# A change to a kernel

A Trainium2 kernel in raw Bass. Each change is traced through the code before it is run; then its result is given, and at the end why.

## The inputs

From the reference program:

~~~python
D_MODEL = 1024
BATCH = 1
SEQ = 512
DEPTH = 2
BLOCK_Q = 128
EPS = 1e-6
NEG_INF = -1e30
ROPE_THETA = 10000.0
MLA_HEADS = 8
MLA_Q_RANK = 256
MLA_KV_RANK = 128
MLA_NOPE = 64
MLA_ROPE = 32
MLA_QK = MLA_NOPE + MLA_ROPE
MLA_V = 64
SB_HEADS = 8
SB_DIM = 64
SB_WIDTH = SB_HEADS * SB_DIM
FOX_HEADS = 16
FOX_DIM = 64
FOX_WIDTH = FOX_HEADS * FOX_DIM
D_FF = ((8 * D_MODEL // 3 + 255) // 256) * 256
EVEN_IN = MLA_Q_RANK + MLA_KV_RANK + MLA_ROPE + 3 * SB_WIDTH
EVEN_OUT = MLA_HEADS * MLA_V + SB_WIDTH
ODD_IN = 3 * FOX_WIDTH + FOX_HEADS
ODD_OUT = FOX_WIDTH
DEPTH_2 = 1
N_MEM = 256
MLSTM_HEADS = 4
MLSTM_HEAD_DIM = D_MODEL // MLSTM_HEADS
MLSTM_DIM = MLSTM_HEADS * MLSTM_HEAD_DIM
MLSTM_CHUNK = 128
CONV_WIDTH = 4
SGU_GROUPS = 8
SGU_GROUP_DIM = D_MODEL // SGU_GROUPS
SGU_DIM = SGU_GROUPS * SGU_GROUP_DIM
SGU_CHUNK = 128
N_BRANCH = 2
IN_WIDTHS = (2 * MLSTM_DIM, MLSTM_DIM, MLSTM_DIM, MLSTM_HEADS, MLSTM_HEADS, SGU_DIM, SGU_DIM, N_BRANCH * D_MODEL)
def setup_inputs(seed=0):
    out = dict(first_inputs(seed))
    for name, value in second_inputs(seed + 1).items():
        if name != "x":
            out[name + "_2"] = value
    return out
def setup_inputs(seed=0):
    import zlib
    import numpy as np
    out = dict(_drawn_inputs(seed))
    spreads = {}
    factors = {'l0_mla_q_a_norm': 3.482,
     'l0_mla_q_norm': 2.677,
     'l0_mla_k_norm': 2.927,
     'norm_mix_g_2': 4.083,
     'b_gate_2': 8.0,
     'conv_b_2': 35.214,
     'mh_norm_g_2': 8.0,
     'sgu_norm_g_2': 5.923,
     'b_s_2': 5.2,
     'norm_x_g_2': 8.0,
     'norm_mem_g_2': 8.0,
     'norm_moe_g_2': 3.078,
     'b_rg_2': 29.988,
     'b_re_2': 19.912,
     'norm_f_g_2': 7.947}
    for name, (base, spread) in spreads.items():
        noise = np.random.default_rng([zlib.crc32(name.encode()), seed]).standard_normal(out[name].shape)
        drawn = base * np.exp(spread * noise) if base else spread * noise
        out[name] = __import__('jax').numpy.asarray(drawn.astype(out[name].dtype))
    for name, factor in factors.items():
        out[name] = (out[name] * factor).astype(out[name].dtype)
    return out
~~~

## The kernel

This version passes the check below. Parts that the changes do not touch are left out, as marked.

~~~python
from contextlib import ExitStack
import numpy as np
import concourse.bass as bass
from concourse import mybir
F32 = mybir.dt.float32
I32 = mybir.dt.int32
F32R = mybir.dt.float32r
U32 = mybir.dt.uint32
ALU = mybir.AluOpType
ACT = mybir.ActivationFunctionType
AX = mybir.AxisListType.X
P = 128
S = 512
NT = S // P
# ... lines 15 to 23 left out
MP = 1024
NMB = 6
# ... lines 26 to 29 left out
MH = 8
# ... lines 31 to 48 left out
class Pair:
    def __init__(self, high, low):
        self.h, self.l, self.high_f = high, low, high.bitcast(F32)
    def __getitem__(self, at):
        return Pair(self.h[at], self.l[at])
# ... lines 54 to 68 left out
def kernel_body(nc, I, out):
# ... lines 70 to 72 left out
    def sb(name, shape, dt=F32):
        return ctx.enter_context(nc.sbuf_tensor(name, shape, dt))
    def sem(name):
        return ctx.enter_context(nc.semaphore(name))
    with ctx:
        x = sb("x", [P, NT, D])
        def sb_twice(name, shape):
            plain = sb(name, shape)
            at = nc.sbuf_base - 4 * int(np.prod(shape[1:]))
            return plain, nc.alloc_sbuf_tensor_at(name + "_parts", shape, F32R, offset=at)
# ... lines 83 to 116 left out
        def area(base, off, *shape, dt=F32):
            n = int(np.prod(shape))
            assert base + off + n <= free, (off, n, free - base)
            at = (base + off, n, dt == F32R)
            if at not in placed:
                placed[at] = nc.alloc_sbuf_tensor_at(f"area{len(placed)}", [P, n], dt, offset=arena + 4 * (base + off))
            v = placed[at][:, :]
            if len(shape) == 2:
                v = v.rearrange("p (a b) -> p a b", b=shape[1])
            if len(shape) == 3:
                v = v.rearrange("p (a b c) -> p a b c", b=shape[1], c=shape[2])
            return v
        ring = [area(0, i * SLOT, SLOT) for i in range(NS)]
        def work(off, *shape):
            return area(NS * SLOT, off, *shape)
        def parts(high, low, *shape):
            return Pair(*(area(NS * SLOT, off, *shape, dt=F32R) for off in (high, low)))
        def act_parts(low):
            return Pair(actR[:, :, :], area(NS * SLOT, low, KD, S, dt=F32R))
        def moe(off, *shape):
            return area(NS * SLOT + NMB * 2 * MP, off, *shape)
        ps = ctx.enter_context(nc.psum_tensor("ps", [P, NBANK, BANK], F32))
# ... lines 139 to 160 left out
        s_sc, s_mx, s_ex = sem("s_sc"), sem("s_mx"), sem("s_ex")
        s_pt, s_pe = sem("s_pt"), sem("s_pe")
        s_o, s_on = sem("s_o"), sem("s_on")
        s_pr, s_pre = sem("s_pr"), sem("s_pre")
# ... lines 165 to 180 left out
        def stage(pe=None, act=None, dve=None, po=None):
            stages.append((pe, act, dve, po))
# ... lines 183 to 187 left out
        class Weights:
            def __init__(self, loads, kt, n, runs, last=True):
# ... lines 190 to 196 left out
                self.at = len(pieces)
                self.begun = 0
                for i, (k0, k1) in enumerate(self.cuts):
                    b = len(pieces) % 2
                    used = (mm, self.m0 + runs) if last and i == len(self.cuts) - 1 else (pu, use(pu, 1) + 1)
                    pieces.append((raw[:, k0:k1, :], (w_full[slot], 16 * loads_at[slot]),
                                   parts(2 * b * PIECE, (2 * b + 1) * PIECE, k1 - k0, n), used))
                chunks.append((loads, kt, n, len(pieces)))
            def product(self, pe, operands, dst, free):
                for i, (k0, k1) in enumerate(self.cuts):
                    pe.wait_ge(w_lo, self.at + i + 1)
                    for r in range(self.runs):
                        if free and i == 0:
                            free(r)
                        for k in range(k0, k1):
                            a, b = operands(r, pieces[self.at + i][2], k - k0, k)
# ... lines 213 to 221 left out
        def high(eng, p):
            raw, full, w, _ = pieces[p]
# ... lines 224 to 228 left out
            else:
                eng.activation(w.h, raw, ACT.Copy).then_inc(w_hi, 1)
        def low(dve, p):
            raw, _, w, _ = pieces[p]
            dve.wait_ge(w_hi, p + 1)
            dve.tensor_tensor(w.l, raw, w.high_f, ALU.subtract).then_inc(w_lo, 1)
        class Split:
            def __init__(self, jobs):
                self.w = [job.w for job in jobs]
            def pieces(self, j, lo, hi):
                if j < len(self.w):
                    n = len(self.w[j].cuts)
                    yield from range(self.w[j].at + max(lo, self.w[j].begun), self.w[j].at + min(hi, n))
# ... lines 242 to 253 left out
        def ahead(early, w):
            early.append(w)
            w.begun = 1
        def begin(dve, early):
            for w in early:
                high(dve, w.at)
                low(dve, w.at)
        class Groups:
            def __init__(self, n, who):
# ... lines 263 to 267 left out
                for k in self.who:
                    base[k] += 1
                    self.freed.append((sems[k], base[k]))
# ... lines 271 to 295 left out
        def norm_stage(src, dst, gain, tiles, buf, early=None):
# ... lines 297 to 312 left out
            def act(act, ch):
# ... lines 314 to 318 left out
                for t in range(tiles):
                    if not tail:
                        act.wait_ge(rsd, rs0 + t + 1)
                    act.activation(diag[:, t, :], ident[:, :], ACT.Copy, scale=r[:, t:t + 1]).then_inc(xsd, 1)
                for g in range(2 * tiles):
                    act.wait_ge(ev, gr.freed[g][1])
                    act.activation(dst[place(g)].h, tmp[:, g % 4], ACT.Copy).then_inc(ea, 1)
# ... lines 326 to 350 left out
            def dve(dve, ch):
                begin(dve, early_here)
                for g in range(2 * tiles + 1):
                    if g < 2 * tiles:
# ... lines 355 to 358 left out
                        dve.tensor_tensor(tmp[:, g % 4], ps[:, gr.bank(g), :].rearrange("p (k s) -> p k s", k=4),
                                          gains[:, 8 * gain + 4 * h:8 * gain + 4 * h + 4].rearrange(
# ... lines 361 to 386 left out
        def take_act(act, src, dst, scale=1.0):
            act.activation(dst, src, ACT.Copy, scale=scale).then_inc(ea, 1)
        def take_dve(dve, src, dst):
            dve.tensor_copy(dst, src).then_inc(ev, 1)
        def plain_stage(jobs, gr):
            sp_ = Split([job for job, _, _ in jobs])
            def pe(pe, ch):
                for job, _, _ in jobs:
                    job.pe(pe)
            def moves(eng, who):
                sp_.start(eng)
                for j, (job, dst, scale) in enumerate(jobs):
                    sp_.before(eng, j)
                    for r in range(job.tiles):
                        if gr.who[job.g0 + r] == who:
                            job.ready(eng, r)
                            if who == "A":
                                take_act(eng, job.src(r), dst(r), scale)
                            else:
                                eng.tensor_scalar(dst(r), job.src(r), scale, None, ALU.mult).then_inc(ev, 1)
                    sp_.after(eng, j)
            stage(pe, lambda act, ch: moves(act, "A"), lambda dve, ch: moves(dve, "V"))
        def out_stage(src, wts):
# ... lines 410 to 427 left out
            def act(act, ch):
                for g in range(8):
                    act.wait_ge(tr, tr0 + g + 1)
                    act.activation(oT[place(g)].h, ps[:, g, :].rearrange("p (k s) -> p k s", k=4),
                                   ACT.Copy).then_inc(ea, 1)
# ... lines 433 to 441 left out
            tails.append(tail)
# ... lines 443 to 451 left out
            def dve2(dve, ch):
                sp_.start(dve)
                for c, job in enumerate(jobs):
# ... lines 455 to 463 left out
        def ffn(gain, wg, wu, wd):
# ... lines 465 to 469 left out
            norm_stage(x, low_x, gain, NT, work(A0 + 4096, 4 * D), early)
            gr = Groups(2 * FT + 16, "V")
            jobs, g = [], 0
            for c0, c1 in runs:
                for c in range(c0, c1):
                    jobs.append((Cols(gr, g, low_x, S, [(kpc(wg[:, 256 * c:256 * c + 256]), 0),
# ... lines 476 to 480 left out
                for h in range(2):
                    for a, b in ((k0, mid), (mid, k1)):
                        jobs.append((Rows(gr, g, gu[:, a - k0:, :], NT,
# ... lines 484 to 487 left out
            sp_ = Split([job for job, _, _ in jobs])
            si0 = use(mida, FT)
            tail = Tail([gr.freed[jobs[-1][0].g0 + t] for t in range(NT)])
            tails.append(tail)
            first = [0, runs[1][0] * 2]
            def pe(pe, ch):
                last = None
                for job, kind, _ in jobs:
                    if kind == "more" and last != "down":
                        gr.wait_taken(pe, job.g0 - 1)
                    job.pe(pe)
                    last = kind
            def act(act, ch):
                sp_.start(act)
                for j, (job, kind, f0) in enumerate(jobs):
                    sp_.before(act, j)
                    if kind == "up":
                        for q in range(2):
                            f = f0 + q
                            job.ready(act, 2 * q)
                            if f >= 4:
                                act.wait_ge(*(sil_used[f - 4]))
                            act.activation(sil[:, f % 4, :], job.src(2 * q), ACT.Silu).then_inc(mida, 1)
                    sp_.after(act, j)
                tail.act(act)
            sil_used = {}
            for job, kind, f0 in jobs:
                if kind == "up":
                    for q in range(2):
                        sil_used[f0 + q] = gr.freed[job.g0 + 2 * q + 1]
            def dve(dve, ch):
                sp_.start(dve)
                for j, (job, kind, f0) in enumerate(jobs):
                    sp_.before(dve, j)
                    if kind == "up":
                        for q in range(2):
                            f = f0 + q
                            d = gu[:, f - first[f >= first[1]], :]
                            s_ = sil[:, f % 4, :]
                            job.ready(dve, 2 * q + 1)
                            dve.wait_ge(mida, si0 + f + 1)
                            ch(dve.tensor_tensor(s_, s_, job.src(2 * q + 1), ALU.mult))
                            ch(dve.tensor_copy(d.h, s_))
                            dve.tensor_tensor(d.l, s_, d.high_f, ALU.subtract).then_inc(ev, 2)
                    elif kind == "down":
                        if j == len(jobs) - 1:
                            begin(dve, tail.early)
                        for t in range(NT):
                            job.ready(dve, t)
                            xx = x[:, t, f0 * 512:f0 * 512 + 512]
                            dve.tensor_tensor(xx, xx, job.src(t), ALU.add).then_inc(ev, 1)
                    sp_.after(dve, j)
            stage(pe, act, dve, tail.po)
        Pb = work(0, 4, 512)
        PT = work(2048, 2, 512)
        A0 = 4 * PIECE
        def causal(v):
            return (v % NT + 1) * P
        def value_bank(u, dv):
            return ps[:, 5 + u % 2, 0:dv]
        def col(v, u):
            return v[:, u % 8:u % 8 + 1]
        def attention(units, length, scores, values, dv, dst, scale, preps=(), fox=False, mlstm=None):
            sc0, mx0, ex0, pt0, pe0, o0, on0 = (use(s, units) for s in (s_sc, s_mx, s_ex, s_pt, s_pe, s_o, s_on))
            npr = units // NT if mlstm else len(preps)
            pr0, pre0 = use(s_pr, npr), use(s_pre, npr)
# ... lines 554 to 560 stand in the diff
                                pe.wait_ge(s_pre, pre0 + n)
                            for t, b in enumerate(blocks):
                                m = pe.transpose(ps[0:b.shape[1], 7, t * P:t * P + P], b, ident[:, :])
                            m.then_inc(s_pr, 1)
                    if mlstm and v < units and v % NT == 0:
                        if v:
                            pe.wait_ge(s_mx, mx0 + v)
                        exponents(pe, v // NT).then_inc(s_pr, 1)
                    if v < units:
# ... lines 570 to 577 stand in the diff
                        for j in range(length(u) // P):
# ... lines 579 to 586 stand in the diff
                        nb = length(u) // P
                        for j in range(nb):
                            m = pe.matmul(value_bank(u, dv), PT[:, u % 2, j * P:j * P + P], values(u, j),
                                          start=(j == 0), stop=(j == nb - 1))
# ... lines 591 to 596 stand in the diff
                        if u >= 2:
# ... lines 598 to 609 stand in the diff
                        b = col(bi, v)
                        if mlstm:
                            e = E[:, v % 4, 0:L]
                            act.activation(e, e, ACT.Exp, bias=b).then_inc(s_t1, 1)
                            if v >= 8:
                                act.wait_ge(s_on, on0 + v - 7)
                            h, i = divmod(v, NT)
                            act.activation(col(em, v), b, ACT.Exp, bias=CS[:, i, h:h + 1]).then_inc(mida, 1)
                        else:
                            if v >= 4:
                                act.wait_ge(s_pt, pt0 + v - 3)
                            if v >= 8:
                                act.wait_ge(s_on, on0 + v - 7)
                            act.activation(Pb[:, v % 4, 0:L], ps[:, v % 3, 0:L], ACT.Exp, bias=b, scale=scale,
                                           accum_out=col(rs, v)).then_inc(s_ex, 1)
            def dve(dve, ch):
                for v in range(units + 4):
                    if v < units:
                        L = length(v)
                        h, i = divmod(v, NT)
                        m1, b, bank = col(mx, v), col(bi, v), ps[:, v % 3, 0:L]
                        if mlstm:
                            dve.wait_ge(s_pr, pr0 + h + 1)
                            if v >= 4:
                                dve.wait_ge(s_ex, ex0 + v - 3)
                            ch(dve.tensor_tensor_reduce(E[:, v % 4, 0:L], ps[:, 7, 0:L], maskz[:, S - L:S], 1.0, -3e38,
                                                        ALU.add, ALU.max, m1))
                            if v >= 8:
                                dve.wait_ge(mida, t2 + v - 7)
                            dve.tensor_scalar(b, m1, 0.0, -1.0, ALU.max, ALU.mult).then_inc(s_mx, 1)
                        else:
                            dve.wait_ge(s_sc, sc0 + v + 1)
                            if length is causal:
                                ch.mark(dve.tensor_tensor_reduce(bank, bank, maskz[:, S - L:S], 1.0, -3e38,
                                                                 ALU.add, ALU.max, m1))
                            else:
                                ch.mark(dve.tensor_reduce(m1, bank, AX, ALU.max))
                    at_max = ch.n
                    if mlstm and 1 <= v <= units:
                        u = v - 1
                        L = length(u)
                        dve.wait_ge(s_sc, sc0 + u + 1)
                        dve.wait_ge(s_t1, t10 + u + 1)
                        if u >= 4:
                            dve.wait_ge(s_pt, pt0 + u - 3)
                        dve.tensor_tensor_reduce(Pb[:, u % 4, 0:L], ps[:, u % 3, 0:L], E[:, u % 4, 0:L],
                                                 DH ** -0.5, 0.0, ALU.mult, ALU.add, col(rs, u)).then_inc(s_ex, 1)
                    if v >= 4:
                        u = v - 4
                        r, q = col(rinv, u), col(rs, u)
                        dve.wait_ge(s_ex, ex0 + u + 1)
                        if mlstm:
                            dve.wait_ge(mida, t2 + u + 1)
                            ch(dve.scalar_tensor_tensor(out=q, in0=q, scalar=-1.0, in1=q, op0=ALU.mult, op1=ALU.max))
                            ch(dve.tensor_scalar(q, q, col(em, u), None, ALU.max))
                        ch.mark(dve.reciprocal(r, q))
                    at_sum = ch.n
                    if v < units and not mlstm:
                        h, i = divmod(v, NT)
                        m1, b = col(mx, v), col(bi, v)
                        ch.wait(at_max)
                        if fox:
                            ch.mark(dve.tensor_scalar(m1, m1, scale, CS[:, i, h:h + 1], ALU.mult, ALU.subtract))
                            at_max = ch.n
                    if v >= 4:
# ... lines 675 to 679 left out
                    if v < units and not mlstm:
# ... lines 681 to 687 left out
                        else:
                            dve.tensor_scalar(b, m1, -scale, None, ALU.mult).then_inc(s_mx, 1)
# ... lines 690 to 696 left out
        for k, name in enumerate(norm_names):
            v = I[name] if len(I[name].shape) == 1 else I[name][0]
            crows.append((crow[8 * k:8 * k + 8, 0:P], v.rearrange("(k p) -> k p", p=P)))
# ... lines 700 to 704 left out
        for r, name in ((FQ, "l1_fox_q_norm"), (FK, "l1_fox_k_norm")):
            for h in range(2):
                crows.append((crow[r:r + 1, P + 64 * h:P + 64 * h + 64], I[name].rearrange("(k p) -> k p", p=64)))
        def every(v):
            return v.rearrange("(a n) -> a n", a=1).to_broadcast([P, v.shape[0]])
# ... lines 710 to 762 left out
        def softplus_stages(n, cs_cols, extra=None):
# ... lines 764 to 774 left out
            def act(act, ch):
                act.wait_ge(midv, v0 + 1)
                ch(act.activation(a, a, ACT.Exp, scale=-1.0))
# ... lines 778 to 788 left out
            src, dst, scale = cs_cols
# ... lines 790 to 793 left out
            def act2(act, ch):
                act.wait_ge(tr, t0 + 2)
                ch(act.activation(dst, ps[0:n, 1, :], ACT.Copy, scale=scale))
            stage(pe2, act2)
        if on(1):
# ... lines 799 to 828 left out
            def rank_act(act, ch):
# ... lines 830 to 836 left out
                for t in range(NT):
                    act.wait_ge(midv, md1 + t + 1)
                    act.activation(cqT[:, :, t * P:t * P + P].h, ctmp[:, t, :].rearrange("p (k s) -> p k s", k=3),
                                   ACT.Copy).then_inc(ea, 1)
# ... lines 841 to 885 left out
            def up_act(act, ch):
                sp1.start(act)
                sp1.before(act, 0)
                for r in range(0, 8, 2):
                    up_q.ready(act, r)
                    take_act(act, up_q.src(r), QrT[:, r // 2, 0:384])
                for r in range(0, 8, 2):
                    up_kv.ready(act, r)
                    s, k, v = kv_views(r)
                    ch(act.activation(k, s[:, :, 0:NOPE], ACT.Copy))
                    take_act(act, s[:, :, NOPE:P], v)
            def up_dve(dve, ch):
                sp1.start(dve)
                sp1.before(dve, 0)
                for r in range(1, 8, 2):
                    up_q.ready(dve, r)
                    take_dve(dve, up_q.src(r), QrT[:, r // 2, 384:768])
                for r in range(1, 8, 2):
                    up_kv.ready(dve, r)
                    s, k, v = kv_views(r)
                    ch(dve.tensor_copy(k, s[:, :, 0:NOPE]))
                    take_dve(dve, s[:, :, NOPE:P], v)
            stage(up_pe, up_act, up_dve)
            ss1, rs1 = use(ssd, 2), use(rsd, 1)
            def heads(v):
                return v.rearrange("p t (h c) -> p (t h) c", c=QK)
            def head_norm(eng, ch, src, dst, which, stat):
                b = [P, NT * MH, QK]
                ch(eng.tensor_tensor(heads(dst), heads(src), stat.rearrange("p (n o) -> p n o", o=1).to_broadcast(b),
                                     ALU.mult))
                ch(eng.tensor_tensor(heads(dst), heads(dst), qg[:, which:which + 1, :].to_broadcast(b), ALU.mult))
                tmp = (sqq, sqk)[which]
                for t in range(NT):
                    d = dst[:, t, :].rearrange("p (h c) -> p h c", c=QK)
                    r1, r2 = d[:, :, NOPE:NOPE + HALF], d[:, :, NOPE + HALF:QK]
                    cs_, sn = (v[:, t:t + 1, :].to_broadcast([P, MH, HALF]) for v in (ropec, ropes))
                    a = [tmp[:, 8 * q:8 * q + 8, 0:HALF] for q in range(4)]
                    ch.mark(eng.tensor_tensor(a[0], r1, cs_, ALU.mult))
                    ch.mark(eng.tensor_tensor(a[1], r2, sn, ALU.mult))
                    ch.mark(eng.tensor_tensor(a[2], r2, cs_, ALU.mult))
                    ch(eng.tensor_tensor(a[3], r1, sn, ALU.mult))
                    ch.mark(eng.tensor_tensor(r1, a[0], a[1], ALU.subtract))
                    ch(eng.tensor_tensor(r2, a[2], a[3], ALU.add))
            def hn_act(act, ch):
                act.activation(sqq, heads(QrT), ACT.Square).then_inc(ssd, 1)
            def hn_dve(dve, ch):
                for t in range(NT):
                    ch.mark(dve.tensor_copy(
                        Kr[:, t, :].rearrange("p (h c) -> p h c", c=QK)[:, :, NOPE:QK],
                        cq0[:, t:t + 1, QR + KVR:C0].to_broadcast([P, MH, RO])))
                ch.wait()
                dve.wait_ge(ssd, ss1 + 1)
                ch(dve.tensor_reduce(st[:, 0:32], sqq, AX, ALU.add))
                ch(dve.tensor_tensor(sqq, heads(Kr), heads(Kr), ALU.mult))
                dve.tensor_reduce(st[:, 32:64], sqq, AX, ALU.add).then_inc(ssd, 1)
                dve.wait_ge(rsd, rs1 + 1)
                head_norm(dve, ch, QrT, Qr, 0, st[:, 0:32])
            def hn_po(po, ch):
                po.wait_ge(ssd, ss1 + 2)
                ch(po.tensor_scalar(st[:, 0:64], st[:, 0:64], 1.0 / QK, EPS, ALU.mult, ALU.add))
                po.tensor_tensor(st[:, 0:64], st[:, 0:64], nhalf[:, :].to_broadcast([P, 64]), ALU.pow).then_inc(rsd, 1)
                po.wait_ge(rsd, rs1 + 1)
                head_norm(po, ch, Kr, Kr, 1, st[:, 32:64])
            stage(None, hn_act, hn_dve, hn_po)
# ... lines 950 to 956 stand in the diff
                pe.wait_ge(s_pre, pre0 + 2 * h + 2)
                L = causal(v)
                return pe.matmul(ps[:, b, 0:L], QT[0:QK, h % 2, i * P:i * P + P], KT[0:QK, h % 2, 0:L],
                                 start=True, stop=True)
            attention(MH * NT, causal, sc_mla,
                      lambda u, j: Vr[:, j, (u // NT) * MV:(u // NT) * MV + MV], MV,
                      lambda h, i: orow[:, i, h * MV:h * MV + MV], QK ** -0.5, preps)
            T1 = work(A0 + 7808, 4, 512)
            U0 = MH * NT
# ... lines 966 to 972 stand in the diff
                        if v >= 3:
                            pe.wait_ge(s_w, w0 + v - 2)
# ... lines 975 to 982 stand in the diff
                        for j in range(causal(u) // P):
# ... lines 984 to 991 stand in the diff
                            pe.wait_ge(s_on, on0 + u - 1)
                        nb = causal(u) // P
                        for j in range(nb):
                            m = pe.matmul(value_bank(u, 64), PT[:, u % 2, j * P:j * P + P],
                                          sbv[:, j, h * 64:h * 64 + 64], start=(j == 0), stop=(j == nb - 1))
                        m.then_inc(s_o, 1)
            def sb_act(act, ch):
                act.preload_act_table_set("natural_log_exp_and_others")
                for v in range(U0 + 3):
                    if v < U0:
                        act.wait_ge(s_sc, sc0 + v + 1)
                        if v >= 4:
                            act.wait_ge(s_w, w0 + v - 3)
                        t1 = T1[:, v % 4, 0:causal(v)]
                        ch(act.activation(t1, ps[:, v % 3, 0:causal(v)], ACT.Abs))
                        ch(act.activation(t1, t1, ACT.Exp, scale=-1.0))
                        act.activation(t1, t1, ACT.Ln, bias=1.0).then_inc(s_t1, 1)
                    if 2 <= v < U0 + 2:
                        u = v - 2
                        act.wait_ge(s_m2, m20 + u + 1)
                        p = Pb[:, u % 4, 0:causal(u)]
                        act.activation(p, p, ACT.Exp).then_inc(s_ex, 1)
                    if v >= 3:
                        u = v - 3
                        L = causal(u)
                        act.wait_ge(s_pt, pt0 + u + 1)
                        if u >= 2:
                            act.wait_ge(s_o, o0 + u - 1)
                        act.activation(PT[:, u % 2, 0:L], ps[:, 3 + u % 2, 0:L], ACT.Copy).then_inc(s_pe, 1)
            def sb_dve(dve, ch):
                for v in range(U0 + 4):
                    if v < U0:
                        dve.wait_ge(s_t1, t10 + v + 1)
                        t1 = T1[:, v % 4, 0:causal(v)]
                        dve.scalar_tensor_tensor(out=t1, in0=ps[:, v % 3, 0:causal(v)], scalar=0.0, in1=t1,
                                                 op0=ALU.max, op1=ALU.add).then_inc(s_sp, 1)
                    if 1 <= v <= U0:
                        u = v - 1
                        L = causal(u)
                        t1 = T1[:, u % 4, 0:L]
                        p = Pb[:, u % 4, 0:L]
                        dve.wait_ge(s_m1, m10 + u + 1)
                        if u >= 4:
                            dve.wait_ge(s_pt, pt0 + u - 3)
                        ch(dve.tensor_tensor_scan(p[:, ::-1], ones[:, 0:1].to_broadcast([P, L]), t1[:, ::-1], 0.0,
                                                  ALU.mult, ALU.add))
                        dve.tensor_tensor(p, ps[:, u % 3, 0:L], p, ALU.subtract).then_inc(s_w, 1)
                    if v >= 4:
                        u = v - 4
                        h, i = divmod(u, NT)
                        dve.wait_ge(s_o, o0 + u + 1)
                        dve.tensor_copy(orow[:, i, 512 + h * 64:512 + h * 64 + 64],
                                        value_bank(u, 64)).then_inc(s_on, 1)
            def sb_po(po, ch):
                for v in range(U0 + 1):
                    if v < U0:
                        dg = T1[:, v % 4, causal(v) - P:causal(v)]
                        po.wait_ge(s_sp, sp0 + v + 1)
                        po.affine_select(out=dg, in_=dg, compare_op=ALU.is_gt, fill=0.0,
                                         base=0, pattern=[[-1, P]], channel_multiplier=1).then_inc(s_m1, 1)
                    if v >= 1:
                        u = v - 1
                        dg = Pb[:, u % 4, causal(u) - P:causal(u)]
                        po.wait_ge(s_w, w0 + u + 1)
# ... lines 1056 to 1061 left out
        if on(3):
# ... lines 1063 to 1081 left out
            fsp = Split([fj] + [job for job, _, _ in qk_jobs] + [job for job, _ in v_jobs])
# ... lines 1083 to 1088 left out
            def fp_pe(pe, ch):
                fj.pe(pe)
                for job, _, _ in qk_jobs:
                    job.pe(pe)
                for job, _ in v_jobs:
                    job.pe(pe)
            def fp_act(act, ch):
                n = 0
                fsp.start(act)
                fsp.before(act, 0)
                fsp.after(act, 0)
                for job, R, j in qk_jobs:
                    fsp.before(act, 1 + j)
                    for t in range(NT):
                        job.ready(act, t)
                        if n >= 2:
                            act.wait_ge(midv, mv2 + n - 1)
                        act.activation(sqf[:, n % 2, :], job.src(t), ACT.Square).then_inc(ssd, 1)
                        act.activation(head_rows(R, t, j), job.src(t).rearrange("p (h c) -> p h c", c=64),
                                       ACT.Copy).then_inc(ea, 1)
                        n += 1
                    fsp.after(act, 1 + j)
                for job, c in v_jobs:
                    fsp.before(act, 5 + c)
                    for t in range(0, NT, 2):
                        job.ready(act, t)
                        take_act(act, job.src(t), FVr[:, t, c * 512:c * 512 + 512])
                    fsp.after(act, 5 + c)
            def fp_norm(eng, ch, which, R):
                eng.wait_ge(rsd, rs2 + which + 1)
                rows_in.wait_taken(eng, 11 + 8 * which)
                for c in range(2):
                    for t in range(NT):
                        r = head_rows(R, t, c)
                        ch.mark(eng.tensor_tensor(r, r, st4[:, 2 * which + c, t, :].rearrange("p (a o) -> p a o", o=1
                                                                                              ).to_broadcast([P, 8, 64]),
                                                  ALU.mult))
                ch.wait()
            def fp_dve(dve, ch):
                fsp.start(dve)
                fsp.before(dve, 0)
                for t in range(NT):
                    fj.ready(dve, t)
                    dve.tensor_tensor(FG[:, 0, t, :], fj.src(t), ffb[:, :], ALU.add).then_inc(ev, 1)
                fsp.after(dve, 0)
                for n in range(16):
                    if n % 4 == 0:
                        fsp.before(dve, 1 + n // 4)
                    dve.wait_ge(ssd, sq0 + n + 1)
                    c, t = divmod(n, NT)
                    dve.tensor_reduce(st4[:, c, t, :], sqf[:, n % 2, :].rearrange("p (h c) -> p h c", c=64), AX,
                                      ALU.add).then_inc(midv, 1)
                    if n % 4 == 3:
                        fsp.after(dve, 1 + n // 4)
                for job, c in v_jobs:
                    fsp.before(dve, 5 + c)
                    for t in range(1, NT, 2):
                        job.ready(dve, t)
                        take_dve(dve, job.src(t), FVr[:, t, c * 512:c * 512 + 512])
                    fsp.after(dve, 5 + c)
            def fp_po(po, ch):
                ch.mark(po.memset(FQr[:, :, 64:65], 1.0))
                for which, R in enumerate((FQr, FKr)):
                    s_ = st[:, which * nn:(which + 1) * nn]
                    po.wait_ge(midv, mv2 + 8 * (which + 1))
                    ch(po.tensor_scalar(s_, s_, 1.0 / 64, EPS, ALU.mult, ALU.add))
                    po.tensor_tensor(s_, s_, nhalf[:, :].to_broadcast([P, nn]), ALU.pow).then_inc(rsd, 1)
                    fp_norm(po, ch, which, R)
            stage(fp_pe, fp_act, fp_dve, fp_po)
            def decay_rows(dve, ch):
                ch(dve.tensor_scalar(FKr[:, :, 64:65].rearrange("p n o -> p (n o)"),
                                     CS[:, :, :].rearrange("p t h -> p (t h)"), 8.0, None, ALU.mult))
            softplus_stages(FH, None, decay_rows)
# ... lines 1162 to 1168 stand in the diff
                pe.wait_ge(s_pre, pre0 + 2 * h + 2)
                return pe.matmul(ps[:, b, 0:causal(v)], FQT[0:FW, h % 2, i * P:i * P + P],
                                 FKT[0:FW, h % 2, 0:causal(v)], start=True, stop=True)
            attention(FH * NT, causal, sc_fox,
                      lambda u, j: FVr[:, j, (u // NT) * 64:(u // NT) * 64 + 64], 64,
                      lambda h, i: orow[:, i, h * 64:h * 64 + 64], 0.125, preps, fox=True)
            out_stage(orow, I["l1_w_o"])
        if on(4):
            ffn(G_F1, I["l1_w_gate"], I["l1_w_up"], I["l1_w_down"])
        late = []
        def load_now(name, dst, src):
            s = sem(name)
            late.append((len(stages), dst, src, s))
            return s, 16
        memr = work(A0 + 19456, MT, D)
        def load_memory():
            return load_now("mem_in", memr, I["mem_2"][0].rearrange("(t p) d -> p t d", p=P))
        if on(5):
            mqk = work(A0, 16, S)
            mv = work(A0 + 8192, NT, D)
            H = work(A0 + 12288, NT, D)
            low_x = act_parts(A0 + 16384)
            acc = work(A0 + 20480, 2, 512)
            CTm = work(A0 + 21504, S)
            E = work(3072, 4, 512)
            w = I["w_in_2"][0]
            early = []
            norm_stage(x, low_x, G_MIX, NT, work(A0, 4 * D), early)
            gr = Groups(28, "V" * 4 + "C" * 16 + "AV" * 4)
            ij = Rows(gr, 0, low_x, NT, [(kpc(w[:, 4096:4104]), 0)], 8)
            qkj = [Cols(gr, 4 + 4 * c, low_x, S, [(kpc(w[:, c * 512:c * 512 + 512]), 0)]) for c in range(4)]
            vj = [Rows(gr, 20 + 4 * c, low_x, NT, [(kpc(w[:, 2048 + c * 512:2560 + c * 512]), 0)], 512)
                  for c in range(2)]
            ahead(early, ij.w)
            msp = Split([ij] + qkj + vj)
            cv0, sl0 = gr.freed[4][1] - 1, use(mida, 16)
            def mp_pe(pe, ch):
                for job in [ij] + qkj + vj:
                    job.pe(pe)
            def mp_act(act, ch):
                msp.start(act)
                msp.before(act, 0)
                msp.after(act, 0)
                for c in range(16):
                    if c % 4 == 0:
                        msp.before(act, 1 + c // 4)
                    act.wait_ge(midv, cv0 + c + 1)
                    act.activation(mqk[:, c, :], acc[:, c % 2, :], ACT.Silu,
                                   bias=cols2[:, CB + c:CB + c + 1]).then_inc(mida, 1)
                    if c % 4 == 3:
                        msp.after(act, 1 + c // 4)
                for c, job in enumerate(vj):
                    msp.before(act, 5 + c)
                    for t in range(0, NT, 2):
                        job.ready(act, t)
                        take_act(act, job.src(t), mv[:, t, c * 512:c * 512 + 512])
                    msp.after(act, 5 + c)
            def mp_dve(dve, ch):
                msp.start(dve)
                msp.before(dve, 0)
                for t in range(NT):
                    ij.ready(dve, t)
                    b = ps[:, gr.bank(t), :]
                    ch(dve.tensor_tensor(FG[:, 1, t, 4:8], b[:, 0:4], bif[:, 0:4], ALU.add))
                    dve.tensor_tensor(FG[:, 0, t, 0:4], b[:, 4:8], bif[:, 4:8], ALU.add).then_inc(ev, 1)
# ... lines 1234 to 1252 left out
                for c, job in enumerate(vj):
# ... lines 1254 to 1306 left out
            def gated_stage(spec, dst_of):
                kinds = [kind for _, kind, _, _ in spec for t in range(NT)]
                gr = Groups(len(kinds), ["A" if k == "gelu" else "C" if k == "bias" else "X" for k in kinds])
                jobs = [(Rows(gr, NT * n, low_x, NT, [(kpc(w[:, c0:c0 + 512]), 0)], 512), kind, half, bcol)
                        for n, (c0, kind, half, bcol) in enumerate(spec)]
                order = [k for k in range(len(kinds)) if kinds[k] != "gelu"]
                a0, u0 = use(mida, len(order)), use(xsd, len(order))
                for n, g in enumerate(order):
                    if gr.who[g] == "X":
                        gr.freed[g] = (mida, a0 + n + 1)
                def steps():
                    n = 0
                    for j, (job, kind, half, bcol) in enumerate(jobs):
# ... lines 1320 to 1322 left out
                def pe(pe, ch):
                    for job, _, _, _ in jobs:
                        job.pe(pe)
                gsp = Split([job for job, _, _, _ in jobs])
                def act(act, ch):
                    gsp.start(act)
                    for n, job, kind, half, _, t, g in steps():
# ... lines 1330 to 1346 left out
                def dve(dve, ch):
# ... lines 1348 to 1360 left out
                    for n, job, kind, half, bcol, t, g in steps():
# ... lines 1362 to 1373 left out
                        todo.append((n, half, bcol, t))
# ... lines 1375 to 1437 left out
        if on(6):
# ... lines 1439 to 1458 left out
            for c in range(2):
                jobs.append((Cols(gr, 4 * c, memT, NM, [(kpc(wkv[:, c * 512:c * 512 + 512]), 0)]), cols_to(xk, c), 1.0))
            for c in range(2):
                jobs.append((Rows(gr, 8 + 2 * c, memT, MT, [(kpc(wkv[:, D + c * 512:D + c * 512 + 512]), 0)], 512),
                             rows_to(xv, c), 1.0))
            for c in range(2):
                jobs.append((Cols(gr, 12 + 4 * c, low_x, S, [(kpc(wq[:, c * 512:c * 512 + 512]), 0)]),
# ... lines 1466 to 1477 left out
        if on(7):
# ... lines 1479 to 1484 left out
            def moe_parts(high, low, *shape):
                return Pair(*(area(NS * SLOT + NMB * 2 * MP, off, *shape, dt=F32R) for off in (high, low)))
# ... lines 1487 to 1524 left out
            def b3(v, n):
                return v.rearrange("p (a o) -> p a o", o=1).to_broadcast([P, v.shape[1], n])
# ... lines 1527 to 1544 left out
            def rt_act(act, ch):
# ... lines 1546 to 1553 left out
                act.activation(xnp.h, xn, ACT.Copy).then_inc(ea, 1)
# ... lines 1555 to 1639 left out
            def piece(q):
                j, i = divmod(q, PM)
                w = matrix(j)
                kt = w.shape[1] // PM
                at = 2 * MP * (q % NMB)
                return w[:, kt * i:kt * i + kt, :], parts(at, at + MP, kt, w.shape[2])
            def after(n):
                return not (isinstance(n, int) and n == 0)
            def split_high(act, n, q):
# ... lines 1649 to 1653 left out
                act.activation(w.h, raw, ACT.Copy).then_inc(x_hi, 1)
# ... lines 1655 to 1664 left out
            def gather(pe, n, half):
                if half == 0:
                    pe.wait_ge(m_oh, n + 1)
                for part, src in enumerate((xnp.h, xnp.l)):
# ... lines 1669 to 1673 left out
            def cols_high(act, n, half):
                act.wait_ge(m_gx, n * 4 + (2 * half + 1))
                act.activation(XT.h[:, 4 * half:4 * half + 4, :], ps[:, half, :].rearrange("p (k s) -> p k s", k=4),
                               ACT.Copy).then_inc(m_gxh, 1)
# ... lines 1678 to 1722 left out
            def turned_high(act, n):
                act.wait_ge(m_tr, n + 1)
                act.activation(HT.h, ps[:, 4, :].rearrange("p (k s) -> p k s", k=4), ACT.Copy).then_inc(m_hh, 1)
# ... lines 1726 to 1729 left out
            def store(act, n, row):
# ... lines 1731 to 1733 left out
                for h in range(2):
                    act.activation(OB[:, h * 512:h * 512 + 512], ps[:, 6 + h, :], ACT.Copy).then_inc(m_o, 1)
# ... lines 1736 to 1881 left out
        def run(eng, which, chain):
            ch = Chain(eng, chain)
            for n, st_ in enumerate(stages):
                if which == 3:
                    for at, dst, src, s in late:
                        if at == n:
# ... lines 1888 to 1893 left out
        def _(pe):
            run(pe, 0, phase)
        @block.scalar
        def _(act):
            run(act, 1, ach)
        @block.vector
        def _(dve):
            run(dve, 2, vch)
        @block.gpsimd
        def _(po):
            run(po, 3, pch)
        @block.sync
        def _(sp):
# ... lines 1907 to 1912 left out
            for c, (loads, kt, n, _) in enumerate(chunks):
# ... lines 1914 to 1916 left out
                for src, c0 in loads:
                    with nc.allow_non_contiguous_dma(reason="narrow weights: gates and router"):
                        sp.dma_start(v[:, :, c0:c0 + src.shape[2]], src).then_inc(w_full[c % NS], 16)
# ... lines 1920 to 1955 left out
def kernel(**inputs):
# ... lines 1957 to 1962 left out
    for name in _INS:
        a = _np.ascontiguousarray(inputs[name])
        arrays[f"in_{name}"] = a
        aps[name] = nc.dram_tensor(f"in_{name}", a.shape, _mybir.dt.from_np(a.dtype), kind="ExternalInput").ap()
# ... lines 1967 to 1970 left out
~~~

## The check

Each version is built for the chip and then run in the instruction-level simulator with its race detector on. The run must end, and the outputs must be finite and agree with the reference within bounds. A version can fail by a data race, a semaphore race, a deadlock, NaN or inf, wrong values, a read of memory that it has not written, or a refusal by the build. The simulator fills memory that was never written with NaN and refuses most reads of bytes that still belong to an earlier tile.

## Change 1, to the kernel above

~~~diff
--- before.py
+++ after.py
@@ -554,7 +554,7 @@
             t10, t2 = (use(s_t1, units), use(mida, units)) if mlstm else (0, 0)
             exponents, E = mlstm or (None, None)
             def pe(pe, ch):
-                for v in range(units + 3):
+                for v in range(units + 4):
                     for n, (at, _, blocks, _, _) in enumerate(preps):
                         if at == v:
                             if n:
@@ -570,8 +570,8 @@
                         if v >= 3:
                             pe.wait_ge(s_ex, ex0 + v - 2)
                         scores(pe, v, v % 3, pre0).then_inc(s_sc, 1)
-                    if 2 <= v < units + 2:
-                        u = v - 2
+                    if 3 <= v < units + 3:
+                        u = v - 3
                         pe.wait_ge(s_ex, ex0 + u + 1)
                         if u >= 2:
                             pe.wait_ge(s_pe, pe0 + u - 1)
@@ -579,8 +579,8 @@
                             m = pe.transpose(ps[:, 3 + u % 2, j * P:j * P + P],
                                              Pb[:, u % 4, j * P:j * P + P], ident[:, :])
                         m.then_inc(s_pt, 1)
-                    if v >= 3:
-                        u = v - 3
+                    if v >= 4:
+                        u = v - 4
                         pe.wait_ge(s_pe, pe0 + u + 1)
                         if u >= 2:
                             pe.wait_ge(s_on, on0 + u - 1)
@@ -591,6 +591,12 @@
                         m.then_inc(s_o, 1)
             def act(act, ch):
                 for v in range(units + 2):
+                    for n, (at, done, _, d, gain) in enumerate(preps):
+                        if at == v:
+                            act.wait_ge(s_pr, pr0 + n + 1)
+                            if done:
+                                act.wait_ge(s_sc, sc0 + done)
+                            act.activation(d, ps[0:d.shape[0], 7, :], ACT.Copy, scale=gain).then_inc(s_pre, 1)
                     if v >= 2:
                         u = v - 2
                         act.wait_ge(s_pt, pt0 + u + 1)
@@ -598,12 +604,6 @@
                             act.wait_ge(s_o, o0 + u - 1)
                         L = length(u)
                         act.activation(PT[:, u % 2, 0:L], ps[:, 3 + u % 2, 0:L], ACT.Copy).then_inc(s_pe, 1)
-                    for n, (at, done, _, d, gain) in enumerate(preps):
-                        if at == v:
-                            act.wait_ge(s_pr, pr0 + n + 1)
-                            if done:
-                                act.wait_ge(s_sc, sc0 + done)
-                            act.activation(d, ps[0:d.shape[0], 7, :], ACT.Copy, scale=gain).then_inc(s_pre, 1)
                     if v < units:
                         L = length(v)
                         act.wait_ge(s_mx, mx0 + v + 1)
@@ -950,7 +950,7 @@
             preps = []
             for h in range(MH):
                 for n, (R, to) in enumerate(((Qr, QT), (Kr, KT))):
-                    preps.append((max(0, 4 * h - 3 + n), max(0, 4 * (h - 1)),
+                    preps.append((max(0, NT * h - 4 + n), max(0, NT * (h - 1)),
                                   [R[:, t, h * QK:h * QK + QK] for t in range(NT)], to[0:QK, h % 2, :], 1.0))
             def sc_mla(pe, v, b, pre0):
                 h, i = divmod(v, NT)
@@ -966,7 +966,7 @@
             sc0, t10, sp0, m10, w0, m20, ex0, pt0, pe0, o0, on0 = (
                 use(s, U0) for s in (s_sc, s_t1, s_sp, s_m1, s_w, s_m2, s_ex, s_pt, s_pe, s_o, s_on))
             def sb_pe(pe, ch):
-                for v in range(U0 + 4):
+                for v in range(U0 + 5):
                     if v < U0:
                         h, i = divmod(v, NT)
                         L = causal(v)
@@ -975,8 +975,8 @@
                         r = slice(64 * (h % 2), 64 * (h % 2) + 64)
                         pe.matmul(ps[:, v % 3, 0:L], sbq[r, h // 2, i * P:i * P + P], sbk[r, h // 2, 0:L],
                                   start=True, stop=True).then_inc(s_sc, 1)
-                    if 3 <= v < U0 + 3:
-                        u = v - 3
+                    if 4 <= v < U0 + 4:
+                        u = v - 4
                         pe.wait_ge(s_ex, ex0 + u + 1)
                         if u >= 2:
                             pe.wait_ge(s_pe, pe0 + u - 1)
@@ -984,8 +984,8 @@
                             m = pe.transpose(ps[:, 3 + u % 2, j * P:j * P + P], Pb[:, u % 4, j * P:j * P + P],
                                              ident[:, :])
                         m.then_inc(s_pt, 1)
-                    if v >= 4:
-                        u = v - 4
+                    if v >= 5:
+                        u = v - 5
                         h = u // NT
                         pe.wait_ge(s_pe, pe0 + u + 1)
                         if u >= 2:
@@ -1162,7 +1162,7 @@
             preps = []
             for h in range(FH):
                 for n, (R, to, g) in enumerate(((FQr, FQT, FQ), (FKr, FKT, FK))):
-                    preps.append((max(0, 4 * h - 3 + n), max(0, 4 * (h - 1)),
+                    preps.append((max(0, NT * h - 4 + n), max(0, NT * (h - 1)),
                                   [R[:, t * FH + h, :] for t in range(NT)], to[0:FW, h % 2, :], cols2[0:FW, g:g + 1]))
             def sc_fox(pe, v, b, pre0):
                 h, i = divmod(v, NT)
~~~

### Trace

1. The diff, hunk by hunk.
 - `attention` PE loop: range `units + 3` becomes `units + 4`.
 - Transposes of Pb into bank `3 + u % 2`: `u = v - 2` becomes `v - 3`.
 - Value products into banks 5 and 6: `u = v - 3` becomes `v - 4`.
 - `attention` ACT loop: the prep copy (bank 7 to QT/KT, waits s_pr and s_sc, increments s_pre) moves ahead of the PT copy (two hunks).
 - MLA preps: entry trips go from `4 * h - 3 + n` to `NT * h - 4 + n`. The `done` value is the same, since NT = 4.
 - `sb_pe`: range +1, transposes at `v - 4`, values at `v - 5` (three hunks).
 - Fox preps: the same trip change as MLA.

2. Trip counts. In `attention`, transposes run for `3 <= v < units + 3`, giving u = 0..units-1. Values run for v = 4..units+3, again u = 0..units-1. ACT still copies u = 0..units-1 over `units + 2` trips, and DVE finishes u = units-1 at v = units+3. In sb, transposes cover v = 4..U0+3 and values v = 5..U0+4, with U0 = 32: 32 each. Every `use(s, units)` total is still met.

3. Does the PT copy stall ACT against the later transposes? ACT trip v waits `s_pt >= u+1`, u = v-2, produced in PE trip v+1. That trip first issues scores v+1, which wait `s_ex >= v-1`, the exp of unit v-2, done in ACT trip v-2. The transposes need the same exp, and `s_pe >= u-1`, which is the copy of unit v-4 in ACT trip v-2. PE trip v before it needs the copy of v-4 for its values, also ACT trip v-2. No wait points forward to ACT trip v's copy or exp.

4. Preps are the sharp case, because ACT trip v now needs PE trip v+1. Take h = 2: preps at v = 4 (n = 4) and 5 (n = 5), `done` = 4. PE trip 5 waits `s_pre >= 5` before its second prep. ACT prep n = 4 sits at the top of ACT trip 4, before the copy of u = 2 that needs PE trip 5. It closes only because the block was moved up; its own waits are s_pr from PE trip 4 and `s_sc >= 4`, i.e. scores 0..3. Scores 8 wait `s_pre >= 6`, met at the top of ACT trip 5, while the copy needing PE trip 8 is in ACT trip 7. No cycle.

5. First trips of preps. h = 0 gives trips 0, 0 and h = 1 gives 0, 1. PE trip 0 does n = 0, waits s_pre 1, does n = 1, waits 2, does n = 2. ACT trip 0 performs the same three in order with `done` = 0 and no earlier wait. h = 1 writes slot 1, which no score of this attention has read. ACT trip 0 has no copy. PE prep n = 3 at trip 1 waits s_pre 3, already given.

6. Can an early prep overwrite a live QT/KT? Head h writes slot h%2, last read by head h-2, whose last score is unit 4(h-1)-1. `s_sc >= 4(h-1)` covers it exactly. Last head of MLA, h = 7: trips 28 and 29, done = 24, head 5 ends at unit 23. Fox h = 15: trips 56, 57, done 56, head 13 ends at 55. Bank 7 is rewritten only after `s_pre >= n`.

7. Does DVE close a loop? In non-mLSTM mode, DVE trip v finishes unit v-4 in lines partly left out, before the s_mx increment of v. Values v-4 now come in PE trip v. They need the copy of v-4 (ACT trip v-2) and `s_on >= u-1`, unit v-6, DVE trip v-2. Transposes v-3 need exp v-3. None needs s_mx of v, so exp v merely has less slack.

8. Slots with longer lives. Pb has four: exp v waits `s_pt >= v-3`, transposes of v-4, PE trip v-1. PT has two: copy u waits `s_o >= u-1`, values u-2 at PE trip u+2, before transposes u at u+3. Banks 3/4 are guarded by `s_pe >= u-1`, banks 5/6 by `s_on >= u-1`, banks 0..2 by `s_ex >= v-2`. The eight-column rs waits `s_on >= v-7`. All are completion increments on engine instructions, as the Trainium skill's PSUM page requires.

9. mLSTM. PE trip v = 4k waits `s_mx >= v` before `exponents`; that is DVE trip v-1. DVE trip v-1 sits behind trip v-2's `s_o` for unit v-6, PE trip v-2. ACT trip v-1 copying v-3 waits for PE trip v, so ACT trip v-1's E exp is delayed, but s_mx of v-1 needs only `s_ex >= v-4`, an old mida and the s_pr of its head's `exponents`, PE trip v-4. Scores v need s_ex of unit v-3, DVE trip v-2, with s_t1 from ACT trip v-3. The chain ends.

10. sb. ACT trip v copies u = v-3, needing PE trip v+1. Its scores wait `s_w >= v-1`, unit v-2, DVE trip v-1, which needs s_t1 of v-1 (ACT trip v-1). Transposes v-3 need the exp of v-3, ACT trip v-1. DVE trip v now waits for values v-4 in PE trip v+1, one trip ahead. Is that a cycle? That PE trip wants w of unit v-2, the copy of v-4 (ACT trip v-1) and s_on of unit v-6 (DVE trip v-2). ACT trip v-1's copy wants PE trip v, whose scores want w of v-3. Gpsimd's mask for v-3 wants w of v-3. Nothing asks for DVE trip v or later.

11. sb slots: in trip u+1 DVE writes Pb for u after `s_pt >= u-3`, i.e. transposes of u-4, PE trip u. Scores v+1 into bank (v+1)%3 follow w of v-2. Last: DVE trip 35 waits values 31 at PE trip 36, which exists. Closed.

12. No operand, shape or address changes, so no new build rule arises. The riskiest access is the second prep transpose per head, which holds PE while ACT may wait on PE; the prep loop placed before the PT copy closes it. The forecast is that the version passes, with a small doubt for the omitted DVE lines.

Verdict before the run: it passes the check (chance of passing: 93 in 100).

### Result

The version passed the check.

## Why change 1 passed

A near version deadlocked:

~~~text
DeadlockException: Deadlock detected!
simulate(): machine quiescent with 16 timeline(s) still parked — deadlock:
  Core 0: PE waits for ACT, ACT waits for PE.
  The program has branches, so an instruction said to be still to come may never run.
  Core 0: PE is stuck at I-764 (Matmult, kernel.py:563): s_pre (Sem133) is 4 and must be >= 5. ACT I-12302 (Activation, kernel.py:606) would add 1, but comes 3 instructions after I-12298, where ACT is stuck; 43 more instructions would add to it.
[cut]
~~~

From that version to this one:

~~~diff
--- before.py
+++ after.py
@@ -592,4 +592,10 @@
             def act(act, ch):
                 for v in range(units + 2):
+                    for n, (at, done, _, d, gain) in enumerate(preps):
+                        if at == v:
+                            act.wait_ge(s_pr, pr0 + n + 1)
+                            if done:
+                                act.wait_ge(s_sc, sc0 + done)
+                            act.activation(d, ps[0:d.shape[0], 7, :], ACT.Copy, scale=gain).then_inc(s_pre, 1)
                     if v >= 2:
                         u = v - 2
@@ -599,10 +605,4 @@
                         L = length(u)
                         act.activation(PT[:, u % 2, 0:L], ps[:, 3 + u % 2, 0:L], ACT.Copy).then_inc(s_pe, 1)
-                    for n, (at, done, _, d, gain) in enumerate(preps):
-                        if at == v:
-                            act.wait_ge(s_pr, pr0 + n + 1)
-                            if done:
-                                act.wait_ge(s_sc, sc0 + done)
-                            act.activation(d, ps[0:d.shape[0], 7, :], ACT.Copy, scale=gain).then_inc(s_pre, 1)
                     if v < units:
                         L = length(v)
~~~

The riskiest place is the second prep of each head. For h = 2, `preps` puts n = 4 at trip 4 and n = 5 at trip 5. PE trip 5 reaches `pe.wait_ge(s_pre, pre0 + n)`, value 5, before the transposes of unit 2, now that `u = v - 3`. ACT trip 4 copies that same unit 2 behind `act.wait_ge(s_pt, pt0 + u + 1)`. The fifth s_pre increment must therefore come ahead of that copy on the in-order ACT queue. Placing `for n, (at, done, _, d, gain) in enumerate(preps):` first in the ACT trip does this. The prep itself needs only the s_pr of PE trip 4 and `s_sc` at 4, the scores of units 0 to 3.

The near version keeps the prep loop after the PT copy. Its message fits: PE I-764 finds s_pre at 4 and needs 5, and ACT I-12302, the prep `Activation`, comes 3 instructions after the stuck I-12298. That instruction is likely part of the unit 2 copy or its waits; the message does not print the semaphore. The deciding rule is in the code: PE trip v + 1 feeds the ACT copy of trip v, so nothing PE needs before the transposes of that trip may follow the copy. The ScalarE strict FIFO is from the Trainium skill's TensorE page.

On a chip. No chip run of this version is shown, and a pass in the simulator leaves that open.

The trace in hindsight. The forecast was right. Step 4 decided it: it found the cycle that the moved block prevents, with the same s_pre value of 5 that the near version's message shows. Step 6 is false in "h = 7: trips 28 and 29": `NT * h - 4 + n` gives 24 and 25. Its `done` of 24 and the end of head 5 at unit 23 are right, so its conclusion stands. Step 7 rested partly on left-out DVE lines, and the last step kept that doubt; the pass settles it for the simulator only.

To carry over. When a pipeline stage is delayed by a trip, list for each in-order engine what the other engine needs before it can produce the delayed result, and check that every such increment is issued ahead of the wait for that result, at the trips where preps occur.
